# A change to a kernel

A Trainium2 kernel in Tile. Each change is traced through the code before it is run; then its result is given, and at the end why.

## The inputs

From the reference program:

~~~python
D_MODEL = 1024
BATCH = 1
SEQ = 512
DEPTH = 1
DEC_BATCH = 8
DEC_SEQ = 4
PAST_LEN = 4096
PAGE_SIZE = 128
SSD_INNER = D_MODEL
SSD_HEAD_DIM = 64
SSD_HEADS = SSD_INNER // SSD_HEAD_DIM
SSD_GROUPS = 2
SSD_STATE = 64
SSD_CONV = 4
SSD_CONV_CH = SSD_INNER + 2 * SSD_GROUPS * SSD_STATE
MLSTM_INNER = D_MODEL
MLSTM_HEADS = 4
MLSTM_HEAD_DIM = MLSTM_INNER // MLSTM_HEADS
CHUNK = 128
D_FF = ((8 * D_MODEL // 3 + 255) // 256) * 256
FFN_CONV = 3
IN_SPLITS = (SSD_INNER, SSD_CONV_CH, SSD_HEADS, MLSTM_INNER, MLSTM_INNER, MLSTM_INNER,
             2 * MLSTM_HEADS, MLSTM_INNER, 2 * D_MODEL)
N_IN = SSD_INNER + SSD_CONV_CH + SSD_HEADS + 4 * MLSTM_INNER + 2 * MLSTM_HEADS + 2 * D_MODEL
ALPHA = (2 * DEPTH) ** 0.25
BETA = (8 * DEPTH) ** -0.25
EPS = 1e-5
kernel_name = "hybrid_ssd_mlstm_convffn_step"
_first_inputs = setup_inputs
_narrow_inputs = setup_inputs
~~~

The reference program's inputs, by name, type and shape:

~~~text
x_prompt: float32 [1, 512, 1024]
x_sample: float32 [8, 4, 1024]
state_ssd: float32 [1, 8, 16, 64, 64]
state_ssd_conv: float32 [1, 8, 3, 1280]
state_mlstm_c: float32 [1, 8, 4, 256, 256]
state_mlstm_n: float32 [1, 8, 4, 256]
state_mlstm_m: float32 [1, 8, 4]
state_ffn_conv: float32 [1, 8, 2, 5632]
w_in: float32 [1, 1024, 8472]
ssd_conv_w: float32 [1, 4, 1280]
ssd_conv_b: float32 [1, 1280]
ssd_dt_bias: float32 [1, 16]
ssd_a_log: float32 [1, 16]
ssd_d: float32 [1, 16]
ssd_norm_w: float32 [1, 1024]
mlstm_gate_b: float32 [1, 8]
mlstm_norm_w: float32 [1, 1024]
w_branch_a: float32 [1, 1024, 1024]
w_branch_b: float32 [1, 1024, 1024]
w_out: float32 [1, 1024, 1024]
ln1_g: float32 [1, 1024]
ln1_b: float32 [1, 1024]
ffn_w_up: float32 [1, 1024, 5632]
ffn_conv_w: float32 [1, 3, 5632]
ffn_conv_b: float32 [1, 5632]
ffn_w_down: float32 [1, 2816, 1024]
ln2_g: float32 [1, 1024]
ln2_b: float32 [1, 1024]
~~~

## The kernel

This version passes the check below. Parts that the changes do not touch are left out, as marked.

~~~python
from contextlib import ExitStack, contextmanager
import concourse.bass as bass
import concourse.tile as tile
from concourse import mybir
from concourse._compat import with_exitstack
F32 = mybir.dt.float32
F32R = mybir.dt.float32r
BF16 = mybir.dt.bfloat16
AF = mybir.ActivationFunctionType
ALU = mybir.AluOpType
PSUM = bass.MemoryType.PSUM
T = 544
TP = 512
HF = ((0, 272), (272, 544))
NB = 8
DFF = 2816
NF = DFF // 128
ALPHA = 2.0 ** 0.25
EPS = 1e-5
BIG = 2.0 ** 100
_P = {}
_n = 0
# ... lines 23 to 29 left out
NPRM = _n
_C = {}
# ... lines 32 to 39 left out
NCON = _n
@with_exitstack
def hybrid_step(ctx: ExitStack, tc: tile.TileContext, h):
    nc = tc.nc
    V, S, G, PE = nc.vector, nc.scalar, nc.gpsimd, nc.tensor
    con = ctx.enter_context(tc.tile_pool(name="con", bufs=1))
    wp = ctx.enter_context(tc.tile_pool(name="wp", bufs=2))
    kt = ctx.enter_context(tc.tile_pool(name="kt", bufs=1))
    pmm = ctx.enter_context(tc.tile_pool(name="pmm", bufs=4, space=PSUM))
    pms = ctx.enter_context(tc.tile_pool(name="pms", bufs=4, space=PSUM))
    def xt(name, dt=F32R):
        return kt.tile([128, T], dt, tag="x", name=name, bufs=16)
    def yt(shape, name, dt=F32):
        return kt.tile(shape, dt, tag="y", name=name, bufs=32)
    def qt(shape, name, dt=F32):
        return kt.tile(shape, dt, tag="q", name=name, bufs=12)
    def mm_ps(name="mm"):
        return pmm.tile([128, 512], F32, tag="mm", name=name)
    def ps(name="ps"):
        return pms.tile([128, 512], F32, tag="ps", name=name)
    def split(hi, lo, src, scale=None):
        if scale is None:
            S.copy(hi, src)
            V.tensor_sub(lo, src, hi.bitcast(F32))
        else:
            S.activation(hi, src, AF.Copy, scale=scale)
            V.scalar_tensor_tensor(lo, src, scale, hi.bitcast(F32), ALU.mult, ALU.subtract)
    def w_tiles():
        raw = wp.tile([128, 1024], F32, tag="raw", name="wraw", bufs=3)
        wh = wp.tile([128, 1024], F32R, tag="wh", name="wh", bufs=2)
        wl = wp.tile([128, 1024], F32R, tag="wl", name="wl", bufs=2)
        return raw, wh, wl
    side = []
    def aside(pieces, rate=1):
        side.append((pieces, rate))
    def load_w(src, n=1024, share=False):
        with tc.high_priority(offset=1000000):
            out = load_w_(src, n, share)
        for _ in range(side[0][1] if side else 0):
            if next(side[0][0], None) is None:
                side.pop(0)
                break
        return out
    def flush():
        while side:
            for _ in side.pop(0)[0]:
                pass
    @contextmanager
    def behind_weights():
        with tc.issue_after(last_split[0].ins), tc.issue_after(last_split[1].ins):
            yield
    last_split = [None, None]
    def load_w_(src, n, share):
        raw, wh, wl = w_tiles()
        nc.sync.dma_start(out=raw[:, :n], in_=src)
        last_split[0] = S.copy(wh[:, :n], raw[:, :n])
        m = 768 if share else n
        last_split[1] = V.tensor_sub(wl[:, :m], raw[:, :m], wh[:, :m].bitcast(F32))
        if m < n:
            G.tensor_sub(wl[:, m:n], raw[:, m:n], wh[:, m:n].bitcast(F32))
        return wh, wl
    def gemm_k(psl, w0, w1, x, first, last, halves=(0, 1)):
        xh, xl = x
        for p, hf in zip(psl, halves):
            a, b = HF[hf]
            PE.matmul(p[:, :272], w0, xh[:, a:b], start=first, stop=False)
            PE.matmul(p[:, :272], w0, xl[:, a:b], start=False, stop=False)
        for p, hf in zip(psl, halves):
            a, b = HF[hf]
            PE.matmul(p[:, :272], w1, xh[:, a:b], start=False, stop=last)
    def gemm(srcs, X, halves=(0, 1), share=False, bank=None):
        if not isinstance(srcs, list):
            srcs = [(srcs, 8)]
        psl = [(bank or mm_ps)() for _ in halves]
        kk = 0
        for src, nk in srcs:
            wh, wl = load_w(src, nk * 128, share)
            for k in range(nk):
                c = slice(k * 128, k * 128 + 128)
                gemm_k(psl, wh[:, c], wl[:, c], X[kk], kk == 0, kk == len(X) - 1, halves)
                kk += 1
        return psl
    epsc = con.tile([128, 4], F32, name="epsc")
    V.memset(epsc[:, 0:1], EPS)
    V.memset(epsc[:, 1:2], -0.5)
    V.memset(epsc[:, 2:3], 4 * EPS)
    warm = yt([128, 128], "warm", BF16)
    V.memset(warm, 1.0)
    S.copy(epsc[:, 3:4], epsc[:, 0:1])
    pwarm = ps("pwarm")
    for i in range(32):
        PE.matmul(pwarm[:, 0:128], warm, warm, start=True, stop=True)
    X = []
    psf = [[mm_ps(), mm_ps()] for _ in range(2)] + [[ps(), ps()] for _ in range(2)]
    prm = con.tile([128, NPRM], F32, name="prm")
    cst = con.tile([128, NCON], F32, name="cst")
    for k2 in range(4):
        raw, wh, wl = w_tiles()
        for k in (2 * k2, 2 * k2 + 1):
            c = slice((k % 2) * 512, (k % 2) * 512 + 512)
            xr = yt([128, T], "xraw")
            nc.sync.dma_start(out=xr, in_=h["xT"][k])
            nc.scalar.dma_start(out=raw[:, c], in_=h["w0"][k])
            X.append((xt("xh"), xt("xl")))
            S.copy(X[k][0], xr)
            if k == 0:
                V.tensor_copy(wh[:, c], raw[:, c])
            V.tensor_sub(X[k][1], xr, X[k][0].bitcast(F32))
            if k == 0:
                V.tensor_sub(wl[:, c], raw[:, c], wh[:, c].bitcast(F32))
            else:
                split(wh[:, c], wl[:, c], raw[:, c])
            for w, part in ((wh, 0), (wh, 1), (wl, 0)):
# ... lines 153 to 161 left out
    def P(name, i=None, n=1):
        a, b = _P[name]
        return prm[:, a:b] if i is None else prm[:, a + i : a + i + n]
    def C(name):
        a, b = _C[name]
        return cst[:, a:b]
    ident = C("ident")
    sela = con.tile([128, 16], F32R, name="sela")
    V.tensor_copy(sela, C("sela"))
    selw = con.tile([128, 4], F32R, name="selw")
    V.tensor_copy(selw, C("selm"))
    selm = con.tile([128, 4], F32R, name="selm")
    V.tensor_scalar(selm, C("selm"), -1.0, None, ALU.mult)
    identb = con.tile([128, 128], BF16, name="identb")
    V.tensor_copy(identb, ident)
    mneg32 = con.tile([128, 16, 32], BF16, name="mneg32")
    V.memset(mneg32, 0.0)
    V.tensor_scalar(
        mneg32[0:32], C("tri32")[0:32].unsqueeze(1).to_broadcast([32, 16, 32]), BIG, -BIG,
        ALU.mult, ALU.add,
    )
    w1 = h["w1"]
    OFF = dict(z=0, xs=8, q=15, k=23, v=31, o=39, ga=47, gb=55)
    mixp = ExitStack()
    big = mixp.enter_context(tc.tile_pool(name="big", bufs=1))
    work = mixp.enter_context(tc.tile_pool(name="work", bufs=1))
    def w2(shape, name, dt=F32):
        return work.tile(shape, dt, tag="w2", name=name, bufs=5)
    def w4(shape, name, dt=F32):
        return work.tile(shape, dt, tag="w4", name=name, bufs=3)
    def vmt(shape, name, dt=F32):
        return work.tile(shape, dt, tag="vm", name=name, bufs=1)
    def tiny(shape, name, dt=F32):
        return work.tile(shape, dt, tag="tiny", name=name, bufs=6)
    tm = big.tile([128, 5, 128], F32, name="tm")
    mHL = big.tile([128, T], F32R, name="mHL")
    wHL = big.tile([128, T], F32R, name="wHL")
    wcb = big.tile([128, 4, 12], F32, name="wcb")
    wse = big.tile([32, 4], F32, name="wse")
    dend = big.tile([32, 16], F32, name="dend")
    mo = big.tile([36, 9], F32, name="mo")
    smp = big.tile([128, 24, 32], F32, name="smp")
    def hl(dst, src, a):
        n = a.stop - a.start
        G.memset(dst.bitcast(F32), 0.0)
        S.copy(dst[0:n], src[a])
        (V if a.start else G).tensor_sub(dst[32 : 32 + n], src[a], dst[0:n].bitcast(F32))
    R = slice(32, 36)
    def row(n, name):
        return qt([n, T], name)
    rmask = row(36, "rmask")
    nc.scalar.dma_start(out=rmask, in_=h["rmask"])
    u = row(68, "u")
    for p, (a, b) in zip(psf[0], HF):
        V.tensor_scalar(
            u[:, a:b], p[0:68, :272], P("rb")[0:68], C("sgn")[0:68], ALU.add, ALU.mult
        )
    ea, w_, lw, z0 = (row(36, n) for n in ("ea", "w_", "lw", "z0"))
    G.memset(z0, 0.0)
    V.scalar_tensor_tensor(ea, u[0:36], -1.0, u[0:36], ALU.mult, ALU.max)
    S.preload_act_table_set("natural_log_exp_and_others")
    S.activation(ea, ea, AF.Exp, scale=-1.0)
    V.tensor_scalar(w_, ea, 1.0, None, ALU.add)
    S.activation(lw, w_, AF.Ln)
    V.scalar_tensor_tensor(w_, w_, -1.0, ea, ALU.add, ALU.subtract)
    V.tensor_scalar(ea, ea, -0.5, 1.0, ALU.mult, ALU.add)
    V.tensor_mul(w_, w_, ea)
    V.scalar_tensor_tensor(w_, u[0:36], 0.0, w_, ALU.max, ALU.subtract)
    sp = lw
    V.tensor_add(sp, w_, lw)
    rt = row(128, "rt")
    G.memset(rt, 0.0)
    V.tensor_copy(rt[0:16], sp[0:16])
# ... lines 235 to 237 left out
    V.tensor_scalar(dtar[0:16], sp[0:16], arow, -1.0, ALU.mult, ALU.mult)
    acs = row(16, "acs")
    V.tensor_tensor_scan(acs, rmask[0:16], dtar[0:16], 0.0, ALU.mult, ALU.add)
    ecs = row(16, "ecs")
    S.activation(ecs, acs, AF.Exp)
    V.tensor_copy(rt[64:80], acs)
    aHL = qt([128, 288], "aHL", F32R)
    G.memset(aHL.bitcast(F32), 0.0)
    ah = qt([16, T], "ah", F32R)
    S.copy(ah, acs)
    for r in range(2):
        o = aHL[:, 0:256].rearrange("p (c t) -> p c t", c=4)
        hi, fu = (
            x[:, 0:512].rearrange("p (c r t) -> p c r t", c=4, r=2)[:, :, r] for x in (ah.bitcast(F32), acs)
        )
        G.tensor_copy(o[64 * r : 64 * r + 16], hi)
        G.tensor_sub(o[64 * r + 32 : 64 * r + 48], fu, hi)
    G.tensor_copy(aHL[0:16, 256:288], ah[:, 512:544].bitcast(F32))
    G.tensor_sub(aHL[32:48, 256:288], acs[:, 512:544], ah[:, 512:544].bitcast(F32))
    aS = aHL[:, 256:288]
    eHL = qt([128, T], "eHL", F32R)
    hl(eHL, ecs, slice(0, 16))
    lf, bcu, gr = ea, w_, u
    V.tensor_scalar(lf[R], sp[R], -1.0, None, ALU.mult)
    V.tensor_tensor_scan(bcu[R], rmask[R], lf[R], 0.0, ALU.mult, ALU.add)
    V.tensor_copy(gr[R], u[64:68])
    V.tensor_sub(gr[R], gr[R], bcu[R])
    V.tensor_copy(rt[R], gr[R])
# ... lines 266 to 269 left out
    mrow, mt, mp, wi = lw, ea, w_, z0
    V.tensor_tensor_scan(mrow[R], z0[R], gr[R], 0.0, ALU.add, ALU.max)
    hl(mHL, mrow, R)
    V.tensor_add(mt[R], bcu[R], mrow[R])
    V.tensor_scalar(mp[R, 0:128], mrow[R, 0:128], -1.0, None, ALU.mult)
    V.tensor_sub(
        mp[R, 128:512].rearrange("p (c t) -> p c t", c=3),
        mt[R, 127:511:128].unsqueeze(2).to_broadcast([4, 3, 128]),
        mrow[R, 128:512].rearrange("p (c t) -> p c t", c=3),
    )
    V.tensor_sub(
        mp[R, 512:544].rearrange("p (c t) -> p c t", c=8),
        m0.unsqueeze(2).to_broadcast([4, 8, 4]),
        mrow[R, 512:544].rearrange("p (c t) -> p c t", c=8),
    )
    S.activation(wi[R], mp[R], AF.Exp)
    hl(wHL, wi, R)
    S.activation(rt[96:100], mt[R], AF.Exp, scale=-1.0)
    V.tensor_copy(mo[R, 0:1], mt[R, 511:512])
# ... lines 289 to 316 left out
    xs = [yt([128, T], "xs") for _ in range(8)]
    def conv(j, psl):
        raw = yt([128, 571], "craw")
        G.memset(raw[:, 0:3], 0.0)
        rs_ = raw[:, 515:571].rearrange("p (b i) -> p b i", b=8)
        G.tensor_copy(rs_[:, :, 0:3], hist[:, j])
        with tc.high_priority(offset=1000000):
# ... lines 324 to 337 left out
        dst = bt if j == 8 else ct if j == 9 else xs[j]
# ... lines 339 to 364 left out
    V.tensor_copy(dend, pt[0:32, 128 : 128 + 16])
    nc.gpsimd.dma_start(out=h["o_sconv"], in_=cvo)
    gps = (slice(0, 64), slice(64, 128))
    SM = slice(512, 544)
    btok = yt([128, 4, 128], "btok")
    pb = ps("pb")
    for c in range(4):
        PE.transpose(pb[:, c * 128 : c * 128 + 128], bt[:, c * 128 : c * 128 + 128], ident)
    S.copy(btok, pb.rearrange("p (c n) -> p c n", c=4))
    cbm = yt([128, 2, 4, 64], "cbm")
    for g in range(2):
        pb = ps("pb")
        for c in range(4):
            for r in range(2):
                tk = slice(c * 128 + r * 64, c * 128 + r * 64 + 64)
                PE.matmul(
                    pb[gps[r], c * 64 : c * 64 + 64], bt[gps[g], tk], ct[gps[g], tk], start=True, stop=True
                )
        V.tensor_mul(
            cbm[:, g], pb[:, 0:256].rearrange("p (c n) -> p c n", c=4),
            C("triq").unsqueeze(1).to_broadcast([128, 4, 64]),
        )
    def ssd_pair(j):
        px = ps("px")
        for c in range(4):
            PE.transpose(px[:, c * 128 : c * 128 + 128], xs[j][:, c * 128 : c * 128 + 128], ident)
        xdt = w2([128, 4, 2, 64], "xdt")
        V.tensor_mul(
            xdt, px.rearrange("p (c i e) -> p c i e", c=4, i=2),
            tm[:, 0:4, j:16:8].unsqueeze(3).to_broadcast([128, 4, 2, 64]),
        )
        sel = yt([128, 3, 2, 64], "sel", F32R)
        S.copy(
            sel, C("selb")[:, 6 * j : 6 * j + 6].rearrange("p (z m) -> p z m", z=3).unsqueeze(3).to_broadcast(
                [128, 3, 2, 64])
        )
        sel = sel.rearrange("p z m e -> p z (m e)")
        pl = ps("pl")
        p4 = pl.rearrange("p (i c t) -> p i c t", i=2, c=4)
        for i in range(2):
            PE.matmul(
                pl[:, 256 * i : 256 * i + 256], sel[:, i], aHL[:, 0:256], start=True, stop=True
            )
        ld = yt([128, 2, 4, 64], "ld")
        for i in range(2):
            asum = tm[:, 0:4, 64 + 8 * i + j : 65 + 8 * i + j].to_broadcast([128, 4, 64])
            V.tensor_tensor(ld[:, i], p4[:, i], asum, ALU.min)
            V.tensor_sub(ld[:, i], ld[:, i], asum)
        S.activation(ld, ld, AF.Exp)
        xdw = w2([128, 4, 2, 64], "xdw")
        for i in range(2):
            G.tensor_mul(xdw[:, :, i], xdt[:, :, i], ld[:, i, :, 63:64].to_broadcast([128, 4, 64]))
        V.tensor_mul(ld, ld, cbm)
        pe_ = ps("pe")
        PE.matmul(pe_, sel[:, 2], eHL[:, 0:512], start=True, stop=True)
        ch = yt([128, 512], "ch")
        V.tensor_mul(ch[:, 64:512], pe_[:, 64:512], ct[:, 64:512])
        cd = tiny([128, 8], "cd")
        V.tensor_copy(cd, pe_[:, 63:512:64])
        pst = [ps("pst") for _ in range(2)]
        for c in range(4):
            for r in range(2):
                for i in range(2):
                    PE.matmul(
                        pst[r][gps[i], c * 64 : c * 64 + 64], btok[gps[r], c, gps[i]], xdw[gps[r], c, i],
                        start=True, stop=True,
                    )
        hv = w2([128, 8, 64], "hv")
        V.tensor_copy(hv[:, 0], pst[0][:, 0:64])
        for k in range(1, 8):
            o = (k // 2) * 64
            V.scalar_tensor_tensor(
                hv[:, k], hv[:, k - 1], cd[:, k : k + 1], pst[k % 2][:, o : o + 64], ALU.mult, ALU.add
            )
        nc.gpsimd.dma_start(out=h["o_hp"][:, j], in_=hv[:, 7])
        py = [ps("py") for _ in range(2)]
        for c in range(4):
            for r in range(2):
                for i in range(2):
                    PE.matmul(
                        py[r][gps[i], c * 64 : c * 64 + 64], xdt[gps[r], c, i], ld[gps[r], i, c],
                        start=True, stop=True,
                    )
        po = ps("po")
        for k in range(1, 8):
            tk = slice(k * 64, k * 64 + 64)
            for i in range(2):
                PE.matmul(po[gps[i], tk], hv[gps[i], k - 1], ch[gps[i], tk], start=True, stop=True)
        x4 = xs[j][:, 0:512].rearrange("p (c r t) -> p c r t", c=4, r=2)
        for r in range(2):
            V.scalar_tensor_tensor(
                x4[:, :, r], x4[:, :, r], P("dd", j), py[r][:, 0:256].rearrange("p (c t) -> p c t", c=4),
                ALU.mult, ALU.add,
            )
        V.tensor_add(xs[j][:, 64:512], xs[j][:, 64:512], po[:, 64:512])
    for j in range(8):
        ssd_pair(j)
    def ssd_samples():
        h0 = []
        for b in range(8):
            t_ = yt([128, 8, 64], "h0")
            nc.sync.dma_start(out=t_, in_=h["h0"][b])
            h0.append(t_)
        btk = tiny([32, 128], "btk")
        pb0, pb1 = ps("pb0"), ps("pb1")
        PE.transpose(pb0[0:32, 0:128], bt[:, SM], ident)
        for g in range(2):
            PE.matmul((pb0, pb1)[g][0:32, 128:160], bt[gps[g], SM], ct[gps[g], SM], start=True, stop=True)
        S.copy(btk, pb0[0:32, 0:128])
        cb_ = tiny([32, 2, 32], "cbs")
        for g in range(2):
            V.tensor_mul(cb_[:, g], (pb0, pb1)[g][0:32, 128:160], C("tri32")[0:32])
        xdt = w4([32, 8, 2, 64], "xdts")
        for q in range(2):
            px = ps("px")
            for j in range(4):
                PE.transpose(px[0:32, j * 128 : j * 128 + 128], xs[4 * q + j][:, SM], ident)
            for i in range(2):
                V.tensor_mul(
                    xdt[:, 4 * q : 4 * q + 4, i],
                    px[0:32].rearrange("p (j i e) -> p j i e", j=4, i=2)[:, :, i],
                    tm[0:32, 4, 8 * i + 4 * q : 8 * i + 4 * q + 4].unsqueeze(2).to_broadcast([32, 4, 64]),
                )
        acm = yt([128, 16, 32], "acm", F32R)
        V.tensor_mul(
            acm, aS.bitcast(F32).unsqueeze(1).to_broadcast([128, 16, 32]),
            sela.bitcast(F32).unsqueeze(2).to_broadcast([128, 16, 32]),
        )
        sd = yt([128, 16, 32], "sd", F32R)
        V.tensor_scalar(
            sd, sela.bitcast(F32).unsqueeze(2).to_broadcast([128, 16, 32]), -1.0, None, ALU.mult
        )
        on = yt([128, 128], "on", F32R)
# ... lines 498 to 502 left out
        p3 = pl.rearrange("p (h t) -> p h t", h=16)
        PE.matmul(p3, on, acm, start=True, stop=False)
        PE.matmul(p3, am, sd, start=False, stop=False)
        PE.matmul(p3, identb, mneg32, start=False, stop=True)
        ld = yt([32, 16, 32], "lds")
        S.activation(ld, p3[0:32], AF.Exp)
        for g in range(2):
            V.tensor_mul(
                ld[:, 8 * g : 8 * g + 8], ld[:, 8 * g : 8 * g + 8],
                cb_[:, g].unsqueeze(1).to_broadcast([32, 8, 32]),
            )
        xw = w4([128, 2, 8, 64], "xw", F32R)
        for i in range(2):
            t_ = yt([32, 8, 64], "xdws")
            V.tensor_mul(
                t_, xdt[:, :, i], dend[:, 8 * i : 8 * i + 8].unsqueeze(2).to_broadcast([32, 8, 64])
            )
            S.copy(xw[0:32, i], t_)
            S.copy(xw[32:64, i], t_)
            V.tensor_sub(xw[64:96, i], t_, xw[0:32, i].bitcast(F32))
            V.tensor_sub(xw[96:128, i], t_, xw[0:32, i].bitcast(F32))
        bst = tiny([128, 128], "bst", F32R)
        S.copy(bst[0:32], btk)
        S.copy(bst[64:96], btk)
        V.tensor_sub(bst[32:64], btk, bst[0:32].bitcast(F32))
        V.tensor_sub(bst[96:128], btk, bst[0:32].bitcast(F32))
        btm = {}
        for g in range(2):
            for q in range(2):
                t_ = yt([128, 4, 128], "btm", F32R)
                G.memset(t_[:, :, gps[1 - g]].bitcast(F32), 0.0)
                V.tensor_mul(
                    t_[:, :, gps[g]], bst[:, gps[g]].bitcast(F32).unsqueeze(1).to_broadcast([128, 4, 64]),
                    C("bm")[:, 4 * q : 4 * q + 4].unsqueeze(2).to_broadcast([128, 4, 64]),
                )
                btm[g, q] = t_
        cs = [tiny([128, 32], "cs", F32R) for _ in range(2)]
        split(cs[0], cs[1], ct[:, SM])
        cm = []
        for q in range(2):
            t_ = yt([128, 4, 128], "cm", F32R)
            G.memset(t_.bitcast(F32), 0.0)
            for part in range(2):
                for g in range(2):
                    o = 64 * part + 32 * g
                    V.tensor_mul(
                        t_[gps[g], :, o : o + 32],
                        cs[part][gps[g]].bitcast(F32).unsqueeze(1).to_broadcast([64, 4, 32]),
                        C("bmq")[gps[g], 128 * q : 128 * q + 128].rearrange("p (b t) -> p b t", b=4),
                    )
            cm.append(t_)
        eg = tiny([16, 2, 2, 32], "eg")
        V.tensor_mul(
            eg, ecs[:, SM].unsqueeze(1).unsqueeze(1).to_broadcast([16, 2, 2, 32]),
            C("g2")[0:16].unsqueeze(1).unsqueeze(3).to_broadcast([16, 2, 2, 32]),
        )
        ee = tiny([16, 8, 8], "ee")
        V.tensor_mul(
            ee, ecs[:, 515:544:4].unsqueeze(1).to_broadcast([16, 8, 8]),
            C("m8")[0:16].unsqueeze(2).to_broadcast([16, 8, 8]),
        )
        pe_ = ps("pe")
        PE.matmul(pe_[:, 0:8], eg.rearrange("p a g t -> p (a g t)"), C("m8")[0:16], start=True, stop=True)
        PE.matmul(
            pe_[:, 8:72].rearrange("p (k b) -> p k b", k=8), C("selg")[0:16], ee, start=True, stop=True
        )
        cd = tiny([128, 72], "cds")
        V.tensor_copy(cd, pe_[:, 0:72])
        cde = cd[:, 8:72].rearrange("p (k b) -> p k b", k=8)
        po = ps("po")
        for b in range(8):
            hh_, hl_ = yt([128, 512], "hh", F32R), yt([128, 512], "hl", F32R)
            f = h0[b].rearrange("p k e -> p (k e)")
            split(hh_, hl_, f)
            for m_, st in ((hh_, b == 0), (hl_, False)):
                PE.matmul(po, cm[b // 4][:, b % 4], m_, start=st, stop=b == 7 and not st and m_ is hl_)
            pst = ps("pst")
            for g in range(2):
                PE.matmul(
                    pst, btm[g, b // 4][:, b % 4], xw[:, g].rearrange("p k e -> p (k e)"),
                    start=g == 0, stop=g == 1,
                )
            G.tensor_mul(h0[b], h0[b], cde[:, :, b : b + 1].to_broadcast([128, 8, 64]))
            V.tensor_add(f, f, pst)
            nc.gpsimd.dma_start(out=h["o_hs"][b], in_=h0[b])
        yo = yt([128, 8, 64], "yo")
        V.tensor_mul(
            yo, po.rearrange("p (k e) -> p k e", k=8), cd[:, 0:8].unsqueeze(2).to_broadcast([128, 8, 64])
        )
        py = ps("py")
        rg = C("rg").rearrange("p (g t) -> p g t", g=2)
        for j in range(8):
            for i in range(2):
                o = py[gps[i], j * 32 : j * 32 + 32]
                PE.matmul(o, xdt[:, j, i], ld[:, 8 * i + j], start=j == 0, stop=False)
        for j in range(8):
            for i in range(2):
                o = py[gps[i], j * 32 : j * 32 + 32]
                PE.matmul(o, yo[:, j], rg[:, i], start=False, stop=j == 7)
        for j in range(8):
            V.scalar_tensor_tensor(
                xs[j][:, SM], xs[j][:, SM], P("dd", j), py[:, j * 32 : j * 32 + 32], ALU.mult, ALU.add
            )
    ssd_samples()
    def qkv_head(hd):
        out = []
        for s in range(3):
            for d in range(2):
                j = 2 * hd + d
                psl = gemm(w1[OFF["qkv"[s]] + j], X)
                t_ = qt([128, T], "qkv"[s])
                for p, (a, b) in zip(psl, HF):
                    S.copy(t_[:, a:b], p[:, :272])
                G.tensor_copy(smp[:, 8 * s + j], t_[:, SM])
                out.append(t_)
        return out[0:2], out[2:4], out[4:6]
    heads = [qkv_head(hd) for hd in range(2)]
    sq = yt([128, T], "sqsum")
    Y = []
    for j in range(8):
        psl = gemm(w1[OFF["z"] + j], X)
        tz = yt([128, T], "tz")
        for p, (a, b) in zip(psl, HF):
            S.activation(tz[:, a:b], p[:, :272], AF.Tanh, scale=0.5)
            V.scalar_tensor_tensor(tz[:, a:b], tz[:, a:b], 1.0, p[:, :272], ALU.add, ALU.mult)
        V.tensor_mul(xs[j], xs[j], tz)
        if j == 0:
            S.activation(sq, xs[j], AF.Square)
        else:
            s2 = yt([128, T], "sq2")
            S.activation(s2, xs[j], AF.Square)
            G.tensor_add(sq, sq, s2)
        yh, yl = yt([128, T], "yh", F32R), yt([128, T], "yl", F32R)
        split(yh, yl, xs[j], scale=P("nw", j))
        Y.append((yh, yl))
    rsa = big.tile([128, T], F32, name="rsa")
    for i, (a, b) in enumerate(HF):
        pq = ps("pq")
        PE.matmul(pq[:, :272], C("mean"), sq[:, a:b], start=True, stop=True)
        S.activation(rsa[:, a:b], pq[:, :272], AF.Ln, bias=epsc[:, 2:3])
    S.activation(rsa, rsa, AF.Exp, scale=-0.5)
    hmt = []
    def o_gate(js):
        for j in js:
            psl = gemm(w1[OFF["o"] + j], X)
            t_ = yt([128, T], "hmt")
            for p, (a, b) in zip(psl, HF):
                S.activation(t_[:, a:b], p[:, :272], AF.Tanh, scale=0.5)
            V.tensor_scalar(t_, t_, 1.0, P("mw", j), ALU.add, ALU.mult)
            hmt.append(t_)
# ... lines 653 to 734 left out
        def product(p, terms):
            for i, ((ah, al), (bh, bl)) in enumerate(terms):
                last = i == len(terms) - 1
                PE.matmul(p, ah, bh, start=i == 0, stop=False)
                PE.matmul(p, ah, bl, start=False, stop=False)
                PE.matmul(p, al, bh, start=False, stop=last)
# ... lines 741 to 904 left out
    def branch_a(j):
        pg = gemm(w1[OFF["ga"] + j], X)
        t_ = yt([128, T], "av")
        for p, (a, b) in zip(pg, HF):
            S.activation(t_[:, a:b], p[:, :272], AF.Tanh, scale=0.5)
        V.scalar_tensor_tensor(t_, t_, 1.0, rsa, ALU.add, ALU.mult)
        pa = gemm(h["wa"][j], Y)
        for p, (a, b) in zip(pa, HF):
            V.tensor_mul(t_[:, a:b], t_[:, a:b], p[:, :272])
        av.append(t_)
    aside(mlstm_head(0, *heads[0]), 2)
    o_gate(range(6))
    flush()
    for hd in (1, 2):
        aside(mlstm_head(hd, *heads[hd]), 2)
        heads.append(qkv_head(hd + 1))
        flush()
    aside(mlstm_head(3, *heads[3]), 3)
    aside(mlstm_samples(), 2)
    o_gate(range(6, 8))
    for j in range(8):
        branch_a(j)
    gb = []
    def gate_b(j):
        pg = gemm(w1[OFF["gb"] + j], X)
        t_ = qt([128, T], "gb")
        for p, (a, b) in zip(pg, HF):
            ins = S.activation(t_[:, a:b], p[:, :272], AF.Tanh, scale=0.5)
        gb.append(t_)
        return ins
    gate_b(0)
    gate_b(1)
    gate_b(2)
    flush()
    H = []
    for j in range(8):
        hh, hl_ = yt([128, T], "hh", F32R), yt([128, T], "hl", F32R)
        split(hh, hl_, hmt[j], scale=0.5)
        H.append((hh, hl_))
    M = []
    for j in range(8):
        if j < 5:
            last_tanh = gate_b(j + 3)
        if j == 1:
            xres = [qt([128, T], "xres") for _ in range(8)]
            for k in range(8):
                nc.gpsimd.dma_start(out=xres[k], in_=h["xT"][k])
        t_ = gb[j]
        pb = gemm(h["wb"][j], H)
        for p, (a, b) in zip(pb, HF):
            V.scalar_tensor_tensor(t_[:, a:b], t_[:, a:b], 1.0, p[:, :272], ALU.add, ALU.mult)
        V.tensor_add(t_, t_, av[j])
        mh, ml = yt([128, T], "mh", F32R), yt([128, T], "ml", F32R)
        split(mh, ml, t_, scale=0.5)
# ... lines 959 to 961 left out
    fp = ffn.enter_context(tc.tile_pool(name="fp", bufs=1))
    def ft(shape, name):
        return fp.tile(shape, F32, tag="fw", name=name, bufs=12)
    def lt(name, bufs):
        return fp.tile([128, 272], F32, tag=name, name=name, bufs=bufs)
    table = "natural_log_exp_and_others"
    class Norm:
        def __init__(self, r, hf, emit, sums, n):
            self.n = n
            self.r, self.hf, self.emit = r, hf, emit
            self.split = emit is emit1
            self.sum, self.sq = (t[:, slice(*HF[hf])] for t in sums)
        def before(self, k):
            if k >= self.n:
                V.scalar_tensor_tensor(self.r[k], self.r[k], ALPHA, self.neg, ALU.mult, ALU.add)
        def tile(self, k, p):
            if k < self.n:
                V.scalar_tensor_tensor(self.r[k], self.r[k], ALPHA, p, ALU.mult, ALU.add)
                if k == 0:
                    G.tensor_copy(self.sum, self.r[0])
                else:
                    G.tensor_add(self.sum, self.sum, self.r[k])
                if k == self.n - 1:
                    self.centre()
            else:
                V.tensor_add(self.r[k], self.r[k], p)
                self.late(k)
        def centre(self):
            c = ps("pcen")[:, :272]
            PE.matmul(c, C("ones"), self.sum, start=True, stop=True)
            self.neg = self.sum
            V.tensor_scalar(self.neg, c, -1.0 / (128 * self.n), None, ALU.mult)
            for k in range(self.n):
                V.tensor_add(self.r[k], self.r[k], self.neg)
                s = self.sq if k == 0 else lt("lsq", 2)
                S.activation(s, self.r[k], AF.Square)
                if k:
                    G.tensor_add(self.sq, self.sq, s)
        def late(self, k):
            s = lt("lsq", 2)
            S.activation(s, self.r[k], AF.Square)
            if k == self.n:
                self.dl, self.va = ps("pdel")[:, :272], ps("pvar")[:, :272]
            PE.matmul(self.dl, C("mean"), self.r[k], start=k == self.n, stop=k == 7)
            if k < 7:
                G.tensor_add(self.sq, self.sq, s)
            else:
                PE.matmul(self.va, C("mean"), self.sq, start=True, stop=False)
                PE.matmul(self.va, C("mean"), s, start=False, stop=True)
# ... lines 1011 to 1029 left out
        def finish_aside(self, n):
            def pieces():
                it = self.finish(n)
                while True:
                    with behind_weights():
                        if next(it, None) is None:
                            return
                    yield 1
            aside(pieces())
        def finish_now(self):
            for _ in self.finish(8):
                pass
    JW, JD = 1, 7
    X1 = [(xt("x1h"), xt("x1l")) for _ in range(8)]
    def emit1(k, hf, x, rs):
        b = P("b1", k)
        V.scalar_tensor_tensor(x, x, P("g1", k), rs, ALU.mult, ALU.mult)
        hi, lo = (t[:, slice(*HF[hf])] for t in X1[k])
        S.activation(hi, x, AF.Identity, bias=b)
        V.scalar_tensor_tensor(lo, x, b, hi.bitcast(F32), ALU.add, ALU.subtract)
    def in_order(product, ln, n):
        for j in range(n):
            product(ln, j)
        for j in range(n, 8):
            product(ln[:1], j)
        ln[0].finish_aside(2 if n < 3 else 4)
        for j in range(n, 8):
            product(ln[1:], j)
        flush()
    def wo(lns, j):
        for ln in lns:
            ln.before(j)
        psl = gemm(h["wo"][j], M, [ln.hf for ln in lns], len(lns) == 1)
        for ln, p in zip(lns, psl):
            ln.tile(j, p[:, :272])
# ... lines 1065 to 1069 left out
    fh = fp.tile([128, 44, 8, 2], F32, name="fh")
    nc.gpsimd.dma_start(out=fh, in_=h["fconv"])
    fo = fp.tile([128, 44, 18], F32, name="fo")
    def up_raw(j):
        raw = ft([128, 562], "fraw")
        G.memset(raw[:, 0:2], 0.0)
        G.tensor_copy(raw[:, 514:562].rearrange("p (b i) -> p b i", b=8)[:, :, 0:2], fh[:, j])
        return raw
    def up_a(raw, p):
        S.copy(raw[:, 2:274], p[:, :272])
    def up_b(raw, p, j):
        rs_ = raw[:, 514:562].rearrange("p (b i) -> p b i", b=8)
        S.copy(raw[:, 274:514], p[:, :240])
        S.copy(rs_[:, :, 2:6], p[:, 240:272].rearrange("p (b i) -> p b i", b=8))
        G.tensor_copy(fo[:, j, 0:2], raw[:, 512:514])
        G.tensor_copy(fo[:, j, 2:18].rearrange("p (b i) -> p b i", b=8), rs_[:, :, 4:6])
# ... lines 1086 to 1089 left out
        for t in range(1, 3):
            V.scalar_tensor_tensor(
                acc[:, 0:560], raw[:, t : t + 560], P("fw", 3 * j + t), acc[:, 0:560], ALU.mult, ALU.add
            )
        return acc
    HS = []
    def up_out(gate, val):
        ins = S.activation(gate[:, 0:560], gate[:, 0:560], AF.Silu)
        hp = ft([128, T], "hp")
        V.tensor_mul(hp[:, 0:512], gate[:, 0:512], val[:, 0:512])
        sv = [x[:, 514:562].rearrange("p (b i) -> p b i", b=8)[:, :, 0:4] for x in (gate, val)]
        V.tensor_mul(hp[:, 512:544].rearrange("p (b i) -> p b i", b=8), sv[0], sv[1])
        new = qt if len(HS) < 6 else yt
        hi, lo = new([128, T], "fh_", F32R), new([128, T], "fl_", F32R)
        split(hi, lo, hp)
        HS.append((hi, lo))
        return ins
    NA = 3
    raws = {}
    ln[1].finish_aside(2)
    for f in range(NA):
        for j in (f, f + NF):
            raws[j] = up_raw(j)
            up_a(raws[j], gemm(h["wu"][j], X1, (0,), True)[0])
    flush()
    for f in range(NF):
        accs = []
        for j in (f, f + NF):
            if f < NA:
                accs.append(up_b(raws[j], gemm(h["wu"][j], X1, (1,), True)[0], j))
            else:
                psl = gemm(h["wu"][j], X1)
                raw = up_raw(j)
                up_a(raw, psl[0])
                accs.append(up_b(raw, psl[1], j))
        last_silu = up_out(*accs)
    nc.gpsimd.dma_start(out=h["o_fconv"], in_=fo)
    r2 = [[ft([128, 2, 272], "r2") for _ in range(4)] for _ in range(2)]
    def emit2(k, hf, x, rs):
        g, b = P("g2", k), P("b2", k)
        if k < 6:
            V.scalar_tensor_tensor(x, x, g, rs, ALU.mult, ALU.mult)
            S.activation(x, x, AF.Identity, bias=b)
        else:
            G.tensor_mul(x, x, rs)
            V.tensor_scalar(x, x, g, b, ALU.mult, ALU.add)
        if k % 2:
            nc.sync.dma_start(out=h["o_y"][hf, k // 2], in_=r2[hf][k // 2])
    def down(lns, j):
        srcs = [(h["wd"][j, :, 0:1024], 8), (h["wd"][j, :, 1024:2048], 8), (h["wd"][j, :, 2048:2816], 6)]
        for ln in lns:
            x = [t[:, slice(*HF[ln.hf])].bitcast(F32) for t in X1[j]]
            G.tensor_add(ln.r[j], x[0], x[1])
            ln.before(j)
        psl = gemm(srcs, HS, [ln.hf for ln in lns], len(lns) == 1)
        for ln, p in zip(lns, psl):
            ln.tile(j, p[:, :272])
# ... lines 1147 to 1156 left out
    def put(name, a):
        lo, hi = _C[name]
        a = np.asarray(a, np.float32)
        assert a.shape[1] == hi - lo, name
        c[: a.shape[0], lo:hi] = a
# ... lines 1162 to 1187 left out
_OUTS = {
# ... lines 1189 to 1191 left out
def kernel(**inputs):
# ... lines 1193 to 1198 left out
    def blocks(w):
        K, N = w.shape
        return np.ascontiguousarray(
            w.reshape(K // 128, 128, N // 128, 128).transpose(2, 1, 0, 3).reshape(N // 128, 128, K)
        )
    def chan(v):
        return v.reshape(-1, 128).T
# ... lines 1206 to 1218 left out
    w0 = np.concatenate([small, xbc[:, 1024:], xbc[:, :128]], 1)
# ... lines 1220 to 1227 left out
    def put(name, val):
        lo, hi = _P[name]
        prm[: val.shape[0], lo:hi] = val
# ... lines 1231 to 1268 left out
    for name, arr in d.items():
        arrays[f"in_{name}"] = arr
        hd[name] = nc.dram_tensor(f"in_{name}", arr.shape, F32, kind="ExternalInput").ap()
    for name, shape in _OUTS.items():
        hd[name] = nc.dram_tensor(f"out_{name}", shape, F32, kind="ExternalOutput").ap()
# ... lines 1274 to 1297 left out
~~~

## The check

Each version is built for the chip and then run in the instruction-level simulator with its race detector on. The run must end, and the outputs must be finite and agree with the reference within bounds. A version can fail by a data race, a semaphore race, a deadlock, NaN or inf, wrong values, a read of memory that it has not written, or a refusal by the build. The simulator fills memory that was never written with NaN and refuses most reads of bytes that still belong to an earlier tile. Tile gives a tile its slot at its first write; tiles of one tag take their slots in the order in which the code first writes them, while other ready work may be reordered; a deadlock over slots is found when the kernel is built.

## Change 1, to the kernel above

~~~diff
--- before.py
+++ after.py
@@ -50,7 +50,7 @@
     def xt(name, dt=F32R):
         return kt.tile([128, T], dt, tag="x", name=name, bufs=16)
     def yt(shape, name, dt=F32):
-        return kt.tile(shape, dt, tag="y", name=name, bufs=32)
+        return kt.tile(shape, dt, tag="y", name=name, bufs=31)
     def qt(shape, name, dt=F32):
         return kt.tile(shape, dt, tag="q", name=name, bufs=12)
     def mm_ps(name="mm"):
@@ -98,26 +98,28 @@
         if m < n:
             G.tensor_sub(wl[:, m:n], raw[:, m:n], wh[:, m:n].bitcast(F32))
         return wh, wl
-    def gemm_k(psl, w0, w1, x, first, last, halves=(0, 1)):
-        xh, xl = x
+    def gemm_k(psl, w, xs, first, last, halves):
         for p, hf in zip(psl, halves):
             a, b = HF[hf]
-            PE.matmul(p[:, :272], w0, xh[:, a:b], start=first, stop=False)
-            PE.matmul(p[:, :272], w0, xl[:, a:b], start=False, stop=False)
-        for p, hf in zip(psl, halves):
-            a, b = HF[hf]
-            PE.matmul(p[:, :272], w1, xh[:, a:b], start=False, stop=last)
+            for i, x in enumerate(xs):
+                PE.matmul(
+                    p[:, :272], w, x[:, a:b], start=first and i == 0, stop=last and i == len(xs) - 1
+                )
     def gemm(srcs, X, halves=(0, 1), share=False, bank=None):
         if not isinstance(srcs, list):
             srcs = [(srcs, 8)]
         psl = [(bank or mm_ps)() for _ in halves]
-        kk = 0
+        k0 = 0
         for src, nk in srcs:
             wh, wl = load_w(src, nk * 128, share)
-            for k in range(nk):
-                c = slice(k * 128, k * 128 + 128)
-                gemm_k(psl, wh[:, c], wl[:, c], X[kk], kk == 0, kk == len(X) - 1, halves)
-                kk += 1
+            for w, low in ((wh, False), (wl, True)):
+                for k in range(nk):
+                    xh, xl = X[k0 + k]
+                    gemm_k(
+                        psl, w[:, k * 128 : k * 128 + 128], (xh,) if low else (xh, xl),
+                        k0 + k == 0 and not low, k0 + k == len(X) - 1 and low, halves,
+                    )
+            k0 += nk
         return psl
     epsc = con.tile([128, 4], F32, name="epsc")
     V.memset(epsc[:, 0:1], EPS)
@@ -196,16 +198,18 @@
     tm = big.tile([128, 5, 128], F32, name="tm")
     mHL = big.tile([128, T], F32R, name="mHL")
     wHL = big.tile([128, T], F32R, name="wHL")
+    aHL = big.tile([128, 288], F32R, name="aHL")
+    eHL = big.tile([128, TP], F32R, name="eHL")
     wcb = big.tile([128, 4, 12], F32, name="wcb")
     wse = big.tile([32, 4], F32, name="wse")
     dend = big.tile([32, 16], F32, name="dend")
     mo = big.tile([36, 9], F32, name="mo")
     smp = big.tile([128, 24, 32], F32, name="smp")
-    def hl(dst, src, a):
+    def hl(dst, src, a, m=T):
         n = a.stop - a.start
         G.memset(dst.bitcast(F32), 0.0)
-        S.copy(dst[0:n], src[a])
-        (V if a.start else G).tensor_sub(dst[32 : 32 + n], src[a], dst[0:n].bitcast(F32))
+        S.copy(dst[0:n], src[a, 0:m])
+        (V if a.start else G).tensor_sub(dst[32 : 32 + n], src[a, 0:m], dst[0:n].bitcast(F32))
     R = slice(32, 36)
     def row(n, name):
         return qt([n, T], name)
@@ -241,9 +245,8 @@
     ecs = row(16, "ecs")
     S.activation(ecs, acs, AF.Exp)
     V.tensor_copy(rt[64:80], acs)
-    aHL = qt([128, 288], "aHL", F32R)
     G.memset(aHL.bitcast(F32), 0.0)
-    ah = qt([16, T], "ah", F32R)
+    ah = row(16, "ah").bitcast(F32R)
     S.copy(ah, acs)
     for r in range(2):
         o = aHL[:, 0:256].rearrange("p (c t) -> p c t", c=4)
@@ -255,8 +258,9 @@
     G.tensor_copy(aHL[0:16, 256:288], ah[:, 512:544].bitcast(F32))
     G.tensor_sub(aHL[32:48, 256:288], acs[:, 512:544], ah[:, 512:544].bitcast(F32))
     aS = aHL[:, 256:288]
-    eHL = qt([128, T], "eHL", F32R)
-    hl(eHL, ecs, slice(0, 16))
+    hl(eHL, ecs, slice(0, 16), TP)
+    ecS = big.tile([16, 32], F32, name="ecS")
+    G.tensor_copy(ecS, ecs[:, 512:544])
     lf, bcu, gr = ea, w_, u
     V.tensor_scalar(lf[R], sp[R], -1.0, None, ALU.mult)
     V.tensor_tensor_scan(bcu[R], rmask[R], lf[R], 0.0, ALU.mult, ALU.add)
@@ -384,7 +388,8 @@
             cbm[:, g], pb[:, 0:256].rearrange("p (c n) -> p c n", c=4),
             C("triq").unsqueeze(1).to_broadcast([128, 4, 64]),
         )
-    def ssd_pair(j):
+    pairs = {}
+    def ssd_a(j):
         px = ps("px")
         for c in range(4):
             PE.transpose(px[:, c * 128 : c * 128 + 128], xs[j][:, c * 128 : c * 128 + 128], ident)
@@ -405,6 +410,8 @@
             PE.matmul(
                 pl[:, 256 * i : 256 * i + 256], sel[:, i], aHL[:, 0:256], start=True, stop=True
             )
+        pe_ = ps("pe")
+        PE.matmul(pe_, sel[:, 2], eHL, start=True, stop=True)
         ld = yt([128, 2, 4, 64], "ld")
         for i in range(2):
             asum = tm[:, 0:4, 64 + 8 * i + j : 65 + 8 * i + j].to_broadcast([128, 4, 64])
@@ -415,12 +422,13 @@
         for i in range(2):
             G.tensor_mul(xdw[:, :, i], xdt[:, :, i], ld[:, i, :, 63:64].to_broadcast([128, 4, 64]))
         V.tensor_mul(ld, ld, cbm)
-        pe_ = ps("pe")
-        PE.matmul(pe_, sel[:, 2], eHL[:, 0:512], start=True, stop=True)
         ch = yt([128, 512], "ch")
         V.tensor_mul(ch[:, 64:512], pe_[:, 64:512], ct[:, 64:512])
         cd = tiny([128, 8], "cd")
         V.tensor_copy(cd, pe_[:, 63:512:64])
+        pairs[j] = xdt, ld, xdw, ch, cd
+    def ssd_b(j):
+        xdt, ld, xdw, ch, cd = pairs[j]
         pst = [ps("pst") for _ in range(2)]
         for c in range(4):
             for r in range(2):
@@ -429,14 +437,6 @@
                         pst[r][gps[i], c * 64 : c * 64 + 64], btok[gps[r], c, gps[i]], xdw[gps[r], c, i],
                         start=True, stop=True,
                     )
-        hv = w2([128, 8, 64], "hv")
-        V.tensor_copy(hv[:, 0], pst[0][:, 0:64])
-        for k in range(1, 8):
-            o = (k // 2) * 64
-            V.scalar_tensor_tensor(
-                hv[:, k], hv[:, k - 1], cd[:, k : k + 1], pst[k % 2][:, o : o + 64], ALU.mult, ALU.add
-            )
-        nc.gpsimd.dma_start(out=h["o_hp"][:, j], in_=hv[:, 7])
         py = [ps("py") for _ in range(2)]
         for c in range(4):
             for r in range(2):
@@ -445,25 +445,43 @@
                         py[r][gps[i], c * 64 : c * 64 + 64], xdt[gps[r], c, i], ld[gps[r], i, c],
                         start=True, stop=True,
                     )
-        po = ps("po")
+        hv = yt([128, 8, 64], "hv")
+        V.tensor_copy(hv[:, 0], pst[0][:, 0:64])
         for k in range(1, 8):
-            tk = slice(k * 64, k * 64 + 64)
-            for i in range(2):
-                PE.matmul(po[gps[i], tk], hv[gps[i], k - 1], ch[gps[i], tk], start=True, stop=True)
+            o = (k // 2) * 64
+            V.scalar_tensor_tensor(
+                hv[:, k], hv[:, k - 1], cd[:, k : k + 1], pst[k % 2][:, o : o + 64], ALU.mult, ALU.add
+            )
+        nc.gpsimd.dma_start(out=h["o_hp"][:, j], in_=hv[:, 7])
         x4 = xs[j][:, 0:512].rearrange("p (c r t) -> p c r t", c=4, r=2)
         for r in range(2):
             V.scalar_tensor_tensor(
                 x4[:, :, r], x4[:, :, r], P("dd", j), py[r][:, 0:256].rearrange("p (c t) -> p c t", c=4),
                 ALU.mult, ALU.add,
             )
+        pairs[j] = hv, ch
+    def ssd_c(j):
+        hv, ch = pairs.pop(j)
+        po = ps("po")
+        for k in range(1, 8):
+            tk = slice(k * 64, k * 64 + 64)
+            for i in range(2):
+                PE.matmul(po[gps[i], tk], hv[gps[i], k - 1], ch[gps[i], tk], start=True, stop=True)
         V.tensor_add(xs[j][:, 64:512], xs[j][:, 64:512], po[:, 64:512])
-    for j in range(8):
-        ssd_pair(j)
+    def ssd_pairs():
+        for j in range(10):
+            if j > 1:
+                ssd_c(j - 2)
+            if j < 8:
+                ssd_a(j)
+            if 0 < j < 9:
+                ssd_b(j - 1)
+            yield 1
     def ssd_samples():
         h0 = []
-        for b in range(8):
+        def load():
             t_ = yt([128, 8, 64], "h0")
-            nc.sync.dma_start(out=t_, in_=h["h0"][b])
+            nc.gpsimd.dma_start(out=t_, in_=h["h0"][len(h0)])
             h0.append(t_)
         btk = tiny([32, 128], "btk")
         pb0, pb1 = ps("pb0"), ps("pb1")
@@ -485,6 +503,7 @@
                     px[0:32].rearrange("p (j i e) -> p j i e", j=4, i=2)[:, :, i],
                     tm[0:32, 4, 8 * i + 4 * q : 8 * i + 4 * q + 4].unsqueeze(2).to_broadcast([32, 4, 64]),
                 )
+        yield 1
         acm = yt([128, 16, 32], "acm", F32R)
         V.tensor_mul(
             acm, aS.bitcast(F32).unsqueeze(1).to_broadcast([128, 16, 32]),
@@ -511,6 +530,7 @@
                 ld[:, 8 * g : 8 * g + 8], ld[:, 8 * g : 8 * g + 8],
                 cb_[:, g].unsqueeze(1).to_broadcast([32, 8, 32]),
             )
+        yield 1
         xw = w4([128, 2, 8, 64], "xw", F32R)
         for i in range(2):
             t_ = yt([32, 8, 64], "xdws")
@@ -521,6 +541,7 @@
             S.copy(xw[32:64, i], t_)
             V.tensor_sub(xw[64:96, i], t_, xw[0:32, i].bitcast(F32))
             V.tensor_sub(xw[96:128, i], t_, xw[0:32, i].bitcast(F32))
+        yield 1
         bst = tiny([128, 128], "bst", F32R)
         S.copy(bst[0:32], btk)
         S.copy(bst[64:96], btk)
@@ -536,6 +557,9 @@
                     C("bm")[:, 4 * q : 4 * q + 4].unsqueeze(2).to_broadcast([128, 4, 64]),
                 )
                 btm[g, q] = t_
+        load()
+        load()
+        yield 1
         cs = [tiny([128, 32], "cs", F32R) for _ in range(2)]
         split(cs[0], cs[1], ct[:, SM])
         cm = []
@@ -553,12 +577,12 @@
             cm.append(t_)
         eg = tiny([16, 2, 2, 32], "eg")
         V.tensor_mul(
-            eg, ecs[:, SM].unsqueeze(1).unsqueeze(1).to_broadcast([16, 2, 2, 32]),
+            eg, ecS.unsqueeze(1).unsqueeze(1).to_broadcast([16, 2, 2, 32]),
             C("g2")[0:16].unsqueeze(1).unsqueeze(3).to_broadcast([16, 2, 2, 32]),
         )
         ee = tiny([16, 8, 8], "ee")
         V.tensor_mul(
-            ee, ecs[:, 515:544:4].unsqueeze(1).to_broadcast([16, 8, 8]),
+            ee, ecS[:, 3:32:4].unsqueeze(1).to_broadcast([16, 8, 8]),
             C("m8")[0:16].unsqueeze(2).to_broadcast([16, 8, 8]),
         )
         pe_ = ps("pe")
@@ -569,8 +593,12 @@
         cd = tiny([128, 72], "cds")
         V.tensor_copy(cd, pe_[:, 0:72])
         cde = cd[:, 8:72].rearrange("p (k b) -> p k b", k=8)
+        load()
+        yield 1
         po = ps("po")
         for b in range(8):
+            if len(h0) < 8:
+                load()
             hh_, hl_ = yt([128, 512], "hh", F32R), yt([128, 512], "hl", F32R)
             f = h0[b].rearrange("p k e -> p (k e)")
             split(hh_, hl_, f)
@@ -585,6 +613,7 @@
             G.tensor_mul(h0[b], h0[b], cde[:, :, b : b + 1].to_broadcast([128, 8, 64]))
             V.tensor_add(f, f, pst)
             nc.gpsimd.dma_start(out=h["o_hs"][b], in_=h0[b])
+            yield 1
         yo = yt([128, 8, 64], "yo")
         V.tensor_mul(
             yo, po.rearrange("p (k e) -> p k e", k=8), cd[:, 0:8].unsqueeze(2).to_broadcast([128, 8, 64])
@@ -603,7 +632,6 @@
             V.scalar_tensor_tensor(
                 xs[j][:, SM], xs[j][:, SM], P("dd", j), py[:, j * 32 : j * 32 + 32], ALU.mult, ALU.add
             )
-    ssd_samples()
     def qkv_head(hd):
         out = []
         for s in range(3):
@@ -616,7 +644,10 @@
                 G.tensor_copy(smp[:, 8 * s + j], t_[:, SM])
                 out.append(t_)
         return out[0:2], out[2:4], out[4:6]
+    aside(ssd_pairs(), 1)
+    aside(ssd_samples(), 3)
     heads = [qkv_head(hd) for hd in range(2)]
+    flush()
     sq = yt([128, T], "sqsum")
     Y = []
     for j in range(8):
~~~

### Trace

**1. Hunks, in order.**
- `yt`: tag "y" goes from `bufs=32` to `bufs=31`.
- `gemm_k`/`gemm`: all `wh` blocks of a source first, then all `wl` blocks; banks of tag "mm" unless `bank` is given, weight tags "wh"/"wl".
- `big` gains `aHL` [128,288] and `eHL` [128,512]; `hl` gains width `m`.
- `aHL` and `eHL` leave tag "q"; `ah` becomes a bitcast of a `row`.
- `ecS` [16,32] in `big` copies `ecs[:, 512:544]`.
- `ssd_pair` becomes `ssd_a`, `ssd_b`, `ssd_c`, driven by `ssd_pairs`; `pe_` moves up and `hv` moves from "w2" to "y".
- `ssd_samples` becomes a generator; `h0` is loaded piecemeal from the gpsimd queue.
- `eg` and `ee` read `ecS`.
- Both generators run aside of `qkv_head(0)` and `qkv_head(1)`, then `flush()`.

**2. New gemm flags.** For X of 8 tiles and one source: k=0, `wh`, i=0 has start true in each half's own bank. The middle k=4 has start and stop false. The last, `wl`, k=7, has `len(xs)` 1 and stop true. For `HS`, k0 runs 0, 8, 16 with nk 8, 8, 6. Start is true only at k0+k=0 in the high pass, and stop only at k0+k=21 in the low pass. The products are still wh·xh, wh·xl and wl·xh. Could a second start clear a partial sum? By the Trainium skill's PSUM page a first-flag clears the bits of its whole bank over the quadrants written, but each half has its own tile and one start. The flags are right.

**3. The moved operands.** `hl(eHL, ecs, slice(0, 16), TP)` memsets all 128 partitions, copies [16,512] into rows 0–15 and subtracts into rows 32–47; all shapes are 512 wide. `mHL` and `wHL` use m=T=544, as wide as their tiles. `PE.matmul(pe_, sel[:, 2], eHL)` yields 512 columns, one bank. `ecS[:, 3:32:4]` picks 3, 7, ..., 31, which are 515, ..., 543 of `ecs`. `G.tensor_copy(ecS, ecs[:, 512:544])` writes every byte that `eg` and `ee` read. GpSimd touches only SBUF here. `ah` is written by `S.copy` before the rearranged reads, through the same bytes. Nothing unwritten is read.

**4. Tag "q" under the aside work.** Two heads write 2·6=12 "q" tiles while SSD pieces are outstanding, and the tag has 12 slots. Does any visible SSD piece still read a "q" row? `aHL`, `eHL` and `ecS` live in `big`; `aS` is a view of `aHL`. Lines 498–502 in `ssd_samples` are hidden, so how `am` is formed cannot be seen. The printed readers need no "q" tile.

**5. Pair pipeline.** Trip j=0: `ssd_a(0)`. Trip 1: a(1), b(0). Trip 2: c(0), a(2), b(1). Trip 8: c(6), b(7). Trip 9: c(7). `pairs[j]` is filled by a, replaced by b and popped by c, so the names resolve. In "w2", a(j) adds xdt and xdw while pair j-1 holds two, four of five slots. "tiny" holds at most two `cd`. In "ps", b takes 2 `pst` and 2 `py`, four slots. Their matmuls need only earlier tiles, and their readers then free them. No cycle arises.

**6. Driver.** The 12 `load_w` calls of two heads give ten trips to `ssd_pairs`, its exhaustion at the eleventh, and three sample pieces at the twelfth; `flush()` runs the rest. In the samples, h0 gets two loads, then one, then one per b until eight. At b=0 `h0` has 4 entries; at b=4 it has 8, and from b=5 none is loaded. `h0[b]` always exists. All work is flushed before `V.tensor_mul(xs[j], xs[j], tz)`.

**7. Space.** `big` grows by 1152+2048+128=3328 bytes per partition. The largest printed "y" tile is `craw`, 571·4=2284 bytes, so dropping one slot returns about that much. Net growth is near 1 KiB; the total cannot be formed from the printed lines.

**8. Tag "y", middle of the kernel.** At `branch_a(7)`: Y 16, `hmt` 8, `av` 8 = 32 live against 31 slots. Does this deadlock? The eighth `av` is first written by the Tanh. The matmuls of `gemm(h["wa"][7], Y)` do not read it: they use the two "mm" banks besides the two of `pg`, and Y's low tiles have their last read there. A slot is freed without the Tanh, so this is only a stall, provided the scheduler takes the ready work, which it may. Hidden `mlstm_head` and `mlstm_samples` may hold "y" tiles too; that is not visible.

**9. Tag "y" in the M loop.** At j=6: H 16, M 14, `av[7]` 1 = 31. This fits exactly.

**10. Tag "y" in the FFN.** `new = qt if len(HS) < 6 else yt` and `for f in range(NF)` with NF = 2816/128 = 22. f=0..5 take 12 "q" tiles, all that tag has. f=6 takes "y" tiles 1 and 2; f=13 takes 15 and 16; f=21 takes 31 and 32. All are kept in `HS`. Does one die before the 32nd is written? Each is read by `gemm(srcs, HS, ...)` in `down` for every output tile j up to 7, so none is released before the last `down`.

**11. Can the last `down` reads run ahead, as in step 8?** `down(…, 0)` accumulates over all 22 tiles, and its third source multiplies by `HS[21][1]`, the 32nd tile. Its bank cannot be finished or read before that. Eight j with two halves need 16 banks' worth of groups, while "mm" has 4; `gemm` is called without `bank`, so later groups wait on those four. "wh" has two slots, and the third source's weights for j=0 are held as well. The reads at j=7 which would free a "y" slot therefore wait on the j=0 group, that waits on `fl_` of f=21, and `fl_` waits on the slot. With 32 buffers the count was exactly 32; with 31 the circle is closed on every schedule. No hunk changes `up_out` or the `qt` count of 12.

**12. Weighing.** The gemm order, the pair pipeline, the `ecS` move and the h0 loads hold on the printed lines. The hidden parts and the space total leave small doubts. The certain fault is the slot count: 32 simultaneously live "y" tiles of `HS` in 31 slots. It should be found as a slot deadlock when the kernel is built, before any value is computed.

Verdict before the run: it deadlocks (chance of passing: 3 in 100).

### Result

The version deadlocked.

~~~text
DeadlockException: Deadlock detected!
Tile fl__12130 (needed by I-12132, InstTensorTensor from kernel.py::63) is waiting for a slot of tag 'y' of pool 'kt' (bufs=31); all of that tag's slots are held by fh__10113, fh__10257, fh__10401, fh__10545, fh__10689, fh__10833, fh__10977, fh__11121, fh__11265, fh__11409, fh__11553, fh__11697, fh__11841, fh__11985, fh__12129, fh__9969, fl__10114, fl__10258, fl__10402, fl__10546, fl__10690, fl__10834, fl__10978, fl__11122, fl__11266, fl__11410, fl__11554, fl__11698, fl__11842, fl__11986, fl__9970.
Tile wh_12466 (needed by I-12469, InstTensorCopy from kernel.py::95) is waiting for a slot of tag 'wh' (without tag= or offset=, a tile's tag is its name) of pool 'wp' (bufs=2); all of that tag's slots are held by wh_12258, wh_12416.
Tile wraw_12623 (needed by I-12626, InstDMACopy from kernel.py::94) is waiting for a slot of tag 'raw' of pool 'wp' (bufs=3); all of that tag's slots are held by wraw_12465, wraw_12519, wraw_12573.
If the tiles on a line above must be live at the same time, raise bufs= for their tag or give some of them another tag.
  line 1305, in kernel: with _tile.TileContext(nc, schedule_with_timeline_sim=True) as tc:
~~~

## Trying a fix

Steps 10 and 11 found it: `fl__12130` waits for tag "y" with bufs=31, held by sixteen `fh_` and fifteen `fl_` tiles. The `wh_12466` and `wraw_12623` lines are queued weights behind it. The last low tile needs storage outside "y".

~~~diff
--- before.py
+++ after.py
@@ -1132,5 +1132,9 @@
         V.tensor_mul(hp[:, 512:544].rearrange("p (b i) -> p b i", b=8), sv[0], sv[1])
         new = qt if len(HS) < 6 else yt
-        hi, lo = new([128, T], "fh_", F32R), new([128, T], "fl_", F32R)
+        hi = new([128, T], "fh_", F32R)
+        if len(HS) < NF - 1:
+            lo = new([128, T], "fl_", F32R)
+        else:
+            lo = fp.tile([128, T], F32R, tag="flast", name="flast", bufs=1)
         split(hi, lo, hp)
         HS.append((hi, lo))
~~~

`HS` now keeps 12 tiles in "q", 31 in "y" and one in `fp`, so the circle opens. The new slot costs 544·4 = 2176 bytes, less than the 2284 or more that the dropped "y" slot returns. `big` is likely closed before `fp` opens, on a left-out line. The message shows scheduling got as far as f=21. The remaining risk is a value fault or a race that the deadlock hid, or the space for the new slot. Chance of passing: 83 in 100.

The patched version passed the check.

The passing run confirms that one low tile outside "y" opens the circle; the patched version was not run on a chip. The patch cures the fault for the check and keeps `bufs=31` and every other hunk. It gives up 2176 bytes per partition in `fp`. That `big` closes before `fp` opens was a guess at a left-out line. Restoring `bufs=32` is another place to mend, untested for space beside the larger `big`.

## Why change 1 failed

The deciding rule is the one in the message's advice: tiles of one tag that must be live at the same time need a slot each, by `bufs=` or by another tag. With `bufs=32` the kernel before the change had exactly as many "y" slots as `HS` keeps there, with none to spare. That equality alone protected the lines in `up_out`, which the change does not touch.

On a chip. The build stops while the instructions are being ordered, so no program exists and nothing reaches a chip.

The trace in hindsight. Steps 10 and 11 decided it, and they hold.

The recounts hold too: 12 "q" tiles, 12 `load_w` calls for two heads, 3328 bytes added to `big`, and 16+14+1 = 31 at j=6 of the M loop. The build got as far as `fl__12130`, so the stall weighed in step 8 did not stop it. Steps 4, 7 and 8 left hidden lines open. The patched version keeps the rest of the change and passed, which supports the gemm, pair and `ecS` steps in the simulator.

To carry over. When the slot count of a shared tag is lowered, count the tiles of that tag that live together in every phase that uses it, including loops the diff does not touch, and compare each sum with the new number. A sum above that number is a deadlock when no held tile can be released without the waiting write, as in `up_out`; where other work can still release one, as step 8 argues, it is only a wait.
